# A change to a kernel

A Trainium2 kernel in raw Bass. Each change is traced through the code before it is run; then its result is given, and at the end why.

## The inputs

From the reference program:

~~~python
D_MODEL = 1024
BATCH = 1
SEQ = 512
DEPTH = 2
CHUNK = 64
N_MIXERS = 2
N_MLSTM = (DEPTH + 1) // 2
N_DIFF = DEPTH // 2
M_HEADS = 4
M_DK = D_MODEL // M_HEADS
M_DV = D_MODEL // M_HEADS
M_CONV = 4
M_IN_COLS = 2 * M_HEADS * M_DK + 2 * M_HEADS * M_DV + 2 * M_HEADS
D_HEADS = 8
D_HD = D_MODEL // (2 * D_HEADS)
D_VD = 2 * D_HD
D_IN_COLS = 3 * D_HEADS * D_VD
Q_BLOCK = 128
REL_BUCKETS = 32
REL_MAX_DIST = 128
D_FF = 2816
FFN_CONV = 3
LN_EPS = 1e-5
DEEPNORM_ALPHA = (2.0 * DEPTH) ** 0.25
DEEPNORM_BETA = (8.0 * DEPTH) ** -0.25
CTX_LEN = 256
GRID_W = 64
HEAD_DIM = 64
N_HEADS = D_MODEL // HEAD_DIM
CONV_CH = D_MODEL // 2
FOURIER_CH = D_MODEL // 2
FOURIER_GROUP = 64
CONV_WIDTH = 3
WIN_ROWS = 8
WIN_COLS = 16
D_FF_2 = 4 * D_MODEL
N_MOD = 6
EPS = 1e-6
_drawn_inputs = setup_inputs
def setup_inputs(seed=0):
    out = dict(first_inputs(seed))
    for name, value in second_inputs(seed + 1).items():
        if name != "x":
            out[name + "_2"] = value
    return out
def setup_inputs(seed=0):
    import zlib
    import numpy as np
    out = dict(_drawn_inputs(seed))
    spreads = {}
    factors = {'m_conv_b': 8.0,
     'm_norm_g': 8.0,
     'd_norm_g': 8.0,
     'f_conv_b': 5.436,
     'ctx_2': 24.464,
     'norm_mix_g_2': 5.683,
     'norm_mlp_g_2': 37.688,
     'na_q_g_2': 200.0,
     'na_k_g_2': 200.0,
     'na_rpb_2': 200.0,
     'c_ctx_2': 8.0,
     'na_w_qkv_2': 8.0,
     'na_w_out_2': 8.0}
    for name, (base, spread) in spreads.items():
        noise = np.random.default_rng([zlib.crc32(name.encode()), seed]).standard_normal(out[name].shape)
        drawn = base * np.exp(spread * noise) if base else spread * noise
        out[name] = __import__('jax').numpy.asarray(drawn.astype(out[name].dtype))
    for name, factor in factors.items():
        out[name] = (out[name] * factor).astype(out[name].dtype)
    return out
~~~

## The kernel

This version passes the check below. Parts that the changes do not touch are left out, as marked.

~~~python
from contextlib import ExitStack
import numpy as np
import concourse.bass as bass
from concourse import mybir
F32 = mybir.dt.float32
F32R = mybir.dt.float32r
ALU = mybir.AluOpType
ACT = mybir.ActivationFunctionType
AX = mybir.AxisListType.X
ds = bass.ds
P = 128
D = 1024
KT = D // P
T = 512
C = 256
TC = T + C
# ... lines 17 to 21 left out
MH, DK = 4, 256
DH, DHD = 8, 64
NH, NHD = 16, 64
GRID = 64
ROWS = T // GRID
# ... lines 27 to 33 left out
    phases, j0, kinds, adas = [], 0, {}, [16]
    def add(kind, n, layer, src, fill, nk=KT, ctx=False, ada=None, **more):
        nonlocal j0
        phases.append(dict(kind=kind, n=n, layer=layer, src=src, fill=fill, nk=nk, ctx=ctx, ada=ada,
                           j0=j0, seen=kinds.get(kind, 0), **more))
# ... lines 39 to 51 left out
            add("up", 2 * tiles, layer, "u", u_fill, ada=up_ada, group=g)
# ... lines 53 to 79 left out
    at, n = {}, 0
# ... lines 81 to 84 left out
        at[name] = (n, n + width)
        n += width
    return at, n
COL, NPRM = columns()
def ada_width(a):
    return 2 if 96 <= a < 164 else 1
def flat(ap):
    return ap.rearrange("p a n -> p (a n)")
class Steps:
    def __init__(self, engine, semaphore):
        self.engine, self.semaphore, self.count, self.offset = engine, semaphore, 0, 0
    def link(self, instruction):
        instruction.then_inc(self.semaphore, 1)
        self.count += 1
        self.engine.wait_ge(self.semaphore, self.offset + self.count)
# ... lines 100 to 104 left out
def at_least(engine, semaphore, value):
    if not (isinstance(value, int) and value <= 0):
        engine.wait_ge(semaphore, value)
def is_first(i):
    return isinstance(i, int) and i == 0
def rounds(engine, n, body, peel=False, steps=None, per=0):
    first = 0
    if peel:
        if steps:
            steps.enter(0, per)
        body(0)
        if steps:
            steps.leave(1)
        first = 1
    if n > first:
        with engine.Fori(first, n) as i:
            if steps:
                steps.enter(i - first if first else i, per)
            body(i)
            if steps:
                steps.leave(n - first)
def build(nc, a, out, stage=8):
    with ExitStack() as stack:
        sem_made = {}
        def S(name):
            if name not in sem_made:
                sem_made[name] = stack.enter_context(nc.semaphore(name))
            return sem_made[name]
        KB = 1024
        base = (nc.sbuf_base + 511) // 512 * 512
        A_X = base
        A_CT = A_X + 16 * KB
        A_B = A_CT + 8 * KB
        A_Y = A_B + 48 * KB
        A_U = A_Y + 24 * KB
        A_W = A_U + 48 * KB
        A_RAW = A_W + 32 * KB
        A_ADA = A_RAW + 8 * KB
        A_T = A_ADA + 8 * KB
        A_C = A_T + 6 * KB
        def at(name, shape, offset, dtype=F32):
            return nc.alloc_sbuf_tensor_at(name, [P] + shape, dtype, offset=offset)
        XT = at("XT", [KT, T], A_X)
        CT = at("CT", [KT, C], A_CT)
# ... lines 149 to 154 left out
        ZS = at("ZS", [TC], A_U)
# ... lines 156 to 161 left out
        TT = at("TT", [2, TC], A_T)
        RS = at("RS", [TC], A_T)
        UF = at("UF", [KT, TC], A_Y)
        SQ = at("SQ", [KT, T], A_B)
# ... lines 166 to 168 left out
        IDENT = at("IDENT", [P], o); o += 512
        MEAN = at("MEAN", [P], o); o += 512
        HALF = at("HALF", [P], o); o += 512
# ... lines 172 to 182 left out
        SM = at("SM", [64], o); o += 256
        assert o <= nc.sbuf_usable_end, (o, nc.sbuf_usable_end)
        QK = at("QK", [16, T], A_B)
# ... lines 186 to 191 left out
        GM = at("GM", [3, T], A_B + 65 * KB)
# ... lines 193 to 195 left out
        PT = at("PT", [2, 4, T], A_U + 24 * KB)
        QD = at("QD", [16, T], A_B)
        VD = at("VD", [4, D], A_B + 32 * KB)
# ... lines 199 to 201 left out
        ZD = at("ZD", [3, 2, T], A_U + 32 * KB)
        PD = at("PD", [2, T], A_U + 24 * KB)
        PTD = at("PTD", [2, T], A_U + 28 * KB)
# ... lines 205 to 208 left out
        FTT = at("FTT", [4, TC], A_Y)
        OH2 = at("OH2", [KT, TC], A_B, F32R)
        OL2 = at("OL2", [KT, TC], A_B + 24 * KB, F32R)
        FG = at("FG", [6, 4, 2 * P], A_U)
        DCS = at("DCS", [2 * P], A_U + 24 * KB)
        DX = at("DX", [2, 4, T], A_U + 25 * KB)
        DC = at("DC", [2, 2, C], A_U + 41 * KB)
        QN = at("QN", [KT, T], A_CT)
        VN = at("VN", [9, D], A_B + 8 * KB)
        KN = at("KN", [KT, TC], A_B + 44 * KB)
        ON = at("ON", [4, D], A_U)
        ZN = at("ZN", [3, T], A_U + 40 * KB)
        PN = at("PN", [2, T], A_U + 20 * KB)
        PTN = at("PTN", [2, T], A_U + 24 * KB)
# ... lines 223 to 229 stand in the diff
        BANK += [stack.enter_context(nc.psum_tensor(f"bank{b}", [P, T], F32)) for b in range(4, 8)]
        def banks_of(p):
            return (0, 1, 4, 7) if p["layer"] < 2 else (0, 1)
# ... lines 233 to 235 left out
        def prm(name, i=0, n=1):
            c = COL[name][0]
            return PRM[:, ds(c + i, n)]
        block = stack.enter_context(nc.Block())
        phases = [p for p in PHASES]
        stop = {1: ("res", 0), 2: ("down", 0), 3: ("res", 1), 4: ("down", 1), 5: ("res2", 2), 6: ("down", 2),
                7: ("res2", 3), 8: ("down", 3)}[stage]
        last = max(n for n, p in enumerate(phases) if (p["kind"], p["layer"]) == stop)
        phases = phases[:last + 1]
        njobs = phases[-1]["j0"] + phases[-1]["n"]
        E_READY = {"u": "u_ready", "h": "h_ready", "o": "o_ready"}
# ... lines 247 to 253 stand in the diff
        hb = sqb = yb = gates = 0
        for p in PHASES:
            if p["kind"] in ("res", "res2") or (p["kind"] == "down" and p["group"] == 0):
# ... lines 257 to 261 left out
            if p["kind"] == "up":
# ... lines 263 to 281 left out
        def _(sp):
# ... lines 283 to 287 left out
            def load_ada(j, s):
                at_least(sp, S("ada_done"), j - 1)
                sp.dma_start(ADA[:, s], a["ast"][ds(j, 1)].rearrange("a p n -> (a p) n")).then_inc(S(f"ada_land{s}"), 16)
# ... lines 291 to 371 left out
        def ffn_gelu(act, j, half):
            act.wait_ge(S("bank_read"), j + 1)
            act.activation(TG[:, half], TG[:, half], ACT.Gelu).then_inc(S("gelu_done"), 1)
        def ffn_hi(act, tile, pair, half):
            act.wait_ge(S("ffn_prod"), pair + 1)
            act.activation(flat(Hh[:, ds(tile, 1), 0:T]), TA2[:, half], ACT.Copy).then_inc(S("h_hi"), 1)
# ... lines 378 to 398 left out
        def diff_exp(act, it):
            n_keys = P * (it % 4 + 1)
            act.wait_ge(S("d_max"), it + 1)
            for c in range(2):
                m, q = 8 + 4 * (it % 2) + c, 16 + 4 * (it % 2) + c
                act.activation(ZD[:, it % 3, c, 0:n_keys], ZD[:, it % 3, c, 0:n_keys], ACT.Exp, bias=SM[:, m:m + 1],
                               accum_out=SM[:, q:q + 1]).then_inc(S("d_exp"), 1)
        def diff_square(act, it):
            h, b = divmod(it, 4)
            act.wait_ge(S("d_o"), it + 1)
# ... lines 409 to 434 stand in the diff
                    act.wait_ge(S("n_exp"), it - 2)
                act.activation(ZN[:, it % 3, 256:512], BANK[2 + it % 2][:, 0:C], ACT.Copy).then_inc(S("n_zc"), 1)
            def numerators(it):
# ... lines 438 to 440 left out
                act.activation(PN[:, it % 2], ZN[:, it % 3], ACT.Exp, bias=SM[:, 8 + it % 2:9 + it % 2],
                               accum_out=SM[:, 16 + it % 2:17 + it % 2]).then_inc(S("n_exp"), 1)
# ... lines 443 to 481 left out
        def _(act):
# ... lines 483 to 513 left out
            def ln_act(p, idx):
# ... lines 515 to 520 left out
                for t in range(KT):
                    act.wait_ge(S("normed"), 8 * k + t + 1)
                    if idx == 3:
                        act.activation(XT[:, t], XT[:, t], ACT.Identity, bias=prm("ln_b", 8 * idx + t),
                                       scale=prm("ln_g", 8 * idx + t)).then_inc(S("x_done"), 1)
# ... lines 526 to 529 left out
            def rms_act(k, ctx):
# ... lines 531 to 536 left out
                for t in range(KT):
                    act.wait_ge(S("rms_normed"), 8 * k + t + 1)
                    for dst in (Uh, UF):
                        ins = act.activation(dst[:, t, 0:T], UF[:, t, 0:T], ACT.Identity, bias=B2[:, t, 0:1], scale=G2[:, t, 0:1])
                        if ctx:
                            ins = act.activation(dst[:, t, T:TC], UF[:, t, T:TC], ACT.Identity, bias=B2[:, t, 1:2],
                                                 scale=G2[:, t, 1:2])
                    ins.then_inc(S("uf_done"), 1)
            def epilogue(i, p, u):
                kind = p["kind"]
                j = i * 4 + (p["j0"] + u)
                jj = i * 4 + (p["seen"] + u)
                jl = i * 4 + u
                bank, cbank = bank_of(p, u), BANK[2 + u % 2]
                if kind == "qk":
                    act.wait_ge(S("bank_read"), j + 1)
                    act.activation(flat(QK[:, ds(jl, 1)]), TT[:, u % 2, 0:T], ACT.Silu).then_inc(S("silu_done"), 1)
                elif kind in ("v", "na_v"):
                    act.wait_ge(S("pe_job"), j + 1)
                    at_least(act, S("v_turned" + kind), jj - 1)
                    if kind == "v":
                        act.activation(TT[:, u % 2, 0:T], bank[:], ACT.Copy).then_inc(S("bank_read"), 1)
                    else:
# ... lines 560 to 565 stand in the diff
                elif kind == "qkcopy":
                    act.wait_ge(S("pe_job"), j + 1)
                    act.activation(flat(QD[:, ds(jl, 1)]), bank[:], ACT.Copy).then_inc(S("bank_read"), 1)
                elif kind == "up":
                    half, pair = u // 2, i * 2 + (p["seen"] // 2 + u // 2)
                    act.wait_ge(S("pe_job"), j + 1)
                    at_least(act, S("h_ready"), pair - 1)
                    w, b = ffn_conv(p, i, u)
                    act.activation((TG if u % 2 else TA2)[:, half], bank[:], ACT.Identity, bias=b, scale=w(2))\
                        .then_inc(S("tap_done"), 1)
                    if not (is_first(i) and half == 0):
# ... lines 577 to 580 left out
                elif kind == "mlp_up":
# ... lines 582 to 584 left out
                    ins = act.activation(TT[:, u % 2, 0:T], bank[:], ACT.Relu)
                    if p["ctx"]:
                        ins = act.activation(TT[:, u % 2, T:TC], cbank[:, 0:C], ACT.Relu)
                    ins.then_inc(S("relu_done"), 1)
                    act.wait_ge(S("bank_read"), j + 1)
                    act.activation(flat(Hh[:, ds(jl, 1), 0:w]), TT[:, u % 2, 0:w], ACT.Copy).then_inc(S("h_hi2"), 1)
                elif kind == "res" or (kind == "down" and p["group"] == 0 and p["layer"] < 2):
# ... lines 592 to 594 left out
                    act.activation(TT[:, u % 2, 0:T], bank[:], ACT.Copy, scale=gate_of(jl)).then_inc(S("bank_read"), 1)
                elif kind == "res2" or (kind == "down" and p["last"] and p["layer"] == 2):
                    sq = i * 4 + (p["sqbase"] + u)
                    act.wait_ge(S("x_tile"), sq + 1)
                    ins = act.activation(TT[:, 1, 0:T], flat(XT[:, ds(jl, 1)]), ACT.Square)
                    if p["ctx"]:
                        ins = act.activation(TT[:, 1, T:TC], flat(CT[:, ds(jl, 1)]), ACT.Square)
                    ins.then_inc(S("x_sq"), 1)
                elif kind == "ab":
                    act.wait_ge(S("pe_job"), j + 1)
                    if u == 0:
                        at_least(act, S("ab_prod"), i)
                        act.activation(AXT[:, 0:T], bank[:], ACT.Copy)
                        act.activation(AXT[:, T:TC], cbank[:, 0:C], ACT.Copy).then_inc(S("bank_read"), 1)
                    elif u == 2:
                        act.wait_ge(S("bank_read"), j + 1)
                        act.activation(flat(OH2[:, ds(i, 1), 0:T]), ACV[:, 1:1 + T], ACT.Copy)
                        act.activation(flat(OH2[:, ds(i, 1), T:TC]), ACV[:, T + 2:T + 2 + C], ACT.Copy).then_inc(S("ab_hi"), 1)
                    elif u == 3:
                        act.activation(flat(FTT[:, ds(i, 1), 0:T]), bank[:], ACT.Copy)
                        act.activation(flat(FTT[:, ds(i, 1), T:TC]), cbank[:, 0:C], ACT.Copy).then_inc(S("bank_read"), 1)
                elif kind in ("na_q", "na_k"):
                    act.wait_ge(S("pe_job"), j + 1)
                    dst = QN if kind == "na_q" else KN
                    ins = act.activation(dst[:, ds(jl, 1), 0:T].rearrange("p a (w r) -> p (a r) w", r=ROWS),
                                         bank[:].rearrange("p (r w) -> p r w", r=ROWS), ACT.Copy)
# ... lines 621 to 626 stand in the diff
                if p["ada"] == 96:
                    act.wait_ge(S("ada_done"), 96)
                    for w in range(2):
# ... lines 630 to 638 left out
                if first(p, "res", 0):
                    act.wait_ge(S("pe_job"), p["j0"])
# ... lines 641 to 652 left out
                    act.activation(RSC[:, 0:16], SS[:, 0:16], ACT.Sqrt, scale=1.0 / DK, bias=prm("eps5")).then_inc(S("m_root"), 1)
# ... lines 654 to 656 left out
                if first(p, "res", 1):
# ... lines 658 to 662 left out
                    act.activation(SM[:, 2:4], SM[:, 0:2], ACT.Exp).then_inc(S("lam_exp"), 1)
# ... lines 664 to 756 left out
        def diff_pe(pe):
            pe.wait_ge(S("bank_read"), D_J_END)
            pe.wait_ge(S("v_out"), 16)
            def scores(it):
                h, b = divmod(it, 4)
                for c in range(2):
                    if it >= 2:
                        pe.wait_ge(S("strip_used"), it - 1)
                    mm = pe.matmul(BANK[2 * (it % 2) + c][:, 0:P * (b + 1)], QD[64 * c:64 * c + 64, h, b * P:(b + 1) * P],
                                   QD[64 * c:64 * c + 64, 8 + h, 0:P * (b + 1)], start=True, stop=True)
                mm.then_inc(S("d_score"), 1)
            def turn(it):
# ... lines 769 to 772 left out
                for s in range(b + 1):
                    mm = pe.transpose(BANK[4 + it % 2][:, s * P:(s + 1) * P], PD[:, it % 2, s * P:(s + 1) * P], IDENT[:])
                mm.then_inc(S("d_turned"), 1)
            def av(it):
# ... lines 777 to 780 left out
                for s in range(b + 1):
                    mm = pe.matmul(BANK[6 + it % 2][:, 0:P], PTD[:, it % 2, s * P:(s + 1) * P], VD[:, s, h * P:(h + 1) * P],
                                   start=s == 0, stop=s == b)
                mm.then_inc(S("d_av"), 1)
# ... lines 785 to 795 left out
        def fourier_pe(pe):
            pe.wait_ge(S("bank_read"), F_J_END)
            pe.wait_ge(S("dft_land"), 48)
            for it in range(12):
# ... lines 800 to 802 left out
                for q in range(2):
                    mm = pe.matmul(BANK[4 + it % 4][:, q * 256:(q + 1) * 256], FTT[:, 2 * half + q, i_ * P:(i_ + 1) * P],
                                   DCS[:], start=True, stop=True)
                mm.then_inc(S("f_first"), 1)
            pe.wait_ge(S("f_g_act"), 6)
            pe.wait_ge(S("f_g_dve"), 6)
            for t in range(4):
                if t >= 2:
                    pe.wait_ge(S("f_lo"), t - 1)
                for tiles, tok0, mats, bank, w in ((4, 0, DX, 4 + 2 * (t % 2), T), (2, 4, DC, 5 + 2 * (t % 2), C)):
                    for i_ in range(tiles):
                        for q in range(2):
                            mm = pe.matmul(BANK[bank][:, 0:w], FG[:, tok0 + i_, t, q * P:(q + 1) * P], mats[:, q, i_],
                                           start=i_ == 0 and q == 0, stop=i_ == tiles - 1 and q == 1)
                mm.then_inc(S("f_second"), 1)
# ... lines 818 to 832 stand in the diff
                r = slice(64 * (h % 2), 64 * (h % 2) + 64)
                if it >= 2:
                    pe.wait_ge(S("n_zc"), it - 1)
                    pe.wait_ge(S("nz_done"), it - 1)
                q = QN[r, h // 2, b * P:(b + 1) * P]
                pe.matmul(BANK[it % 2][:, 0:256], q, KN[r, h // 2, NA_KEY0[b]:NA_KEY0[b] + 256], start=True, stop=True)
                pe.matmul(BANK[2 + it % 2][:, 0:C], q, KN[r, h // 2, T:TC], start=True, stop=True).then_inc(S("n_score"), 1)
            def turn(it):
# ... lines 841 to 843 left out
                for s in range(4):
                    mm = pe.transpose(BANK[4 + it % 2][:, s * P:(s + 1) * P], PN[:, it % 2, s * P:(s + 1) * P], IDENT[:])
                mm.then_inc(S("n_turned"), 1)
            def av(it):
# ... lines 848 to 853 left out
                for s, tile in enumerate((v0, v1, 7, 8)):
                    mm = pe.matmul(BANK[6 + it % 2][:, 0:NHD], PTN[:, it % 2, s * P:(s + 1) * P],
                                   VN[:, tile, h * NHD:(h + 1) * NHD], start=s == 0, stop=s == 3)
                mm.then_inc(S("n_av"), 1)
# ... lines 858 to 869 left out
        def _(pe):
            pe.wait_ge(S("gate_lo"), 1)
            for k in range(KT):
                pe.wait_ge(S("u_ready"), k + 1)
                for m, (w, x) in enumerate(((GWh, Uh), (GWh, Ul), (GWl, Uh))):
                    mm = pe.matmul(BANK[2][:], w[:, k], x[:, k, 0:T], start=k == 0 and m == 0, stop=k == KT - 1 and m == 2)
            mm.then_inc(S("gates_pe"), 1)
            def v_turn(i, p, u):
                kind = p["kind"]
                j = i * 4 + (p["j0"] + u)
                jj = i * 4 + (p["seen"] + u)
                pe.wait_ge(S("bank_read"), j + 1)
                if kind == "v":
                    at_least(pe, S("v_out"), jj - 1)
                    for b in range(4):
# ... lines 885 to 894 stand in the diff
                    pe.wait_ge(S("lo_done"), j + 1)
                    at_least(pe, S("bank_read"), j + 1 - len(banks_of(p)))
# ... lines 897 to 902 stand in the diff
                            mm = pe.matmul(bank_of(p, u)[:], w[:, u, k], x[:, k, 0:T], start=st and m == 0, stop=en and m == 2)
                            if p["ctx"]:
                                mm = pe.matmul(BANK[2 + u % 2][:, 0:C], w[:, u, k], x[:, k, T:TC],
                                               start=st and m == 0, stop=en and m == 2)
                    mm.then_inc(S("pe_job"), 1)
                    if p["kind"] in ("v", "na_v") and not (u == 0 and is_first(i)):
                        v_turn(i, p, u - 1)
            def ln_pe(idx):
                pe.wait_ge(S("z_sum"), idx + 1)
                pe.matmul(BANK[5][:], MEAN[:], ZS[:, 0:T], start=True, stop=True).then_inc(S("mean_sum"), 1)
                for t in range(KT):
                    pe.wait_ge(S("squared"), 8 * idx + t + 1)
                    mm = pe.matmul(BANK[6][:], MEAN[:], SQ[:, t], start=t == 0, stop=t == KT - 1)
                mm.then_inc(S("var_sum"), 1)
            def rms_pe(k, ctx):
                pe.wait_ge(S("zsq_sum"), k)
                mm = pe.matmul(BANK[5][:], MEAN[:], ZS[:, 0:T], start=True, stop=True)
                if ctx:
                    mm = pe.matmul(BANK[6][:, 0:C], MEAN[:], ZS[:, T:TC], start=True, stop=True)
                mm.then_inc(S("ms_sum"), 1)
            for n, p in enumerate(phases):
                if first(p, "v", 0):
                    pe.wait_ge(S("const_land"), 16 * 4)
                    pe.wait_ge(S("gate_rows"), 1)
                    for q in range(2):
                        for b in range(4):
                            mm = pe.transpose(BANK[2][:, 16 * q + 4 * b:16 * q + 4 * b + 4], GM[0:4, 1 + q, b * P:(b + 1) * P],
                                              IDENT[0:4, 0:4])
                    mm.then_inc(S("gate_cols_pe"), 1)
                if first(p, "res", 0):
                    mlstm_pe(pe)
                if first(p, "res", 1):
                    diff_pe(pe)
                if first(p, "res2", 2):
# ... lines 937 to 943 stand in the diff
                if what and what[0] == "ln":
                    ln_pe(what[1])
                    if what[1] == 3 and p is not phases[-1]:
                        for t in range(KT):
                            pe.wait_ge(S("sq0"), t + 1)
                            pe.matmul(BANK[5][:], MEAN[:], UF[:, t, 0:T], start=t == 0, stop=t == KT - 1)
                            mm = pe.matmul(BANK[6][:, 0:C], MEAN[:], UF[:, t, T:TC], start=t == 0, stop=t == KT - 1)
                        mm.then_inc(S("ms_sum"), 1)
                elif what and p is not phases[-1]:
                    rms_pe(what[1], what[2])
        @block.vector
        def _(dve):
# ... lines 956 to 1029 left out
            def conv(dst, bank, taps, weight, bias, begun=False):
                if not begun:
                    link(dve.tensor_scalar(dst, bank[:], weight(taps - 1), bias, ALU.mult, ALU.add))
                for back in range(1, taps):
                    ins = dve.scalar_tensor_tensor(out=dst[:, back:T], in0=bank[:, 0:T - back], scalar=weight(taps - 1 - back),
# ... lines 1035 to 1048 left out
            def residual(i, p, u, bank, cbank):
                jl, j = i * 4 + u, i * 4 + (p["j0"] + u)
                dve.wait_ge(S("pe_job"), j + 1)
                ins = dve.scalar_tensor_tensor(out=flat(XT[:, ds(jl, 1)]), in0=bank[:], scalar=gate_of(jl),
                                               in1=flat(XT[:, ds(jl, 1)]), op0=ALU.mult, op1=ALU.add)
                if p["ctx"]:
                    ins = dve.scalar_tensor_tensor(out=flat(CT[:, ds(jl, 1)]), in0=cbank[:, 0:C], scalar=gate_of(jl, 1),
                                                   in1=flat(CT[:, ds(jl, 1)]), op0=ALU.mult, op1=ALU.add)
                ins.then_inc(S("bank_read"), 1)
                dve.wait_ge(S("bank_read"), j + 1)
# ... lines 1059 to 1064 left out
            def epilogue(i, p, u):
# ... lines 1066 to 1071 left out
                if kind == "qk":
                    dve.wait_ge(S("pe_job"), j + 1)
                    at_least(dve, S("silu_done"), jj - 1)
                    conv(TT[:, u % 2, 0:T], bank, 4, lambda k: PRM[:, ds(i * 16 + (COL["mconv_w"][0] + 4 * u + k), 1)],
                         prm("mconv_b", jl))
                elif kind == "v":
                    dve.wait_ge(S("v_turnedv"), jj + 1)
                    src = BANK[5 + u % 2][:].rearrange("p (b n) -> p b n", b=4)
                    if p["layer"] == 0:
                        head, half = i * 2 + u // 2, u % 2
                        dst = VX[:, :, ds(head, 1), half * P:(half + 1) * P].rearrange("p b a n -> p b (a n)")
# ... lines 1083 to 1089 stand in the diff
                        dve.tensor_copy(VN[:, 4 * q:4 * q + n, ds(jl * P, P)],
                                        BANK[5 + q][:, 0:n * P].rearrange("p (b n) -> p b n", b=n)).then_inc(S("vn_out"), 1)
                elif kind == "up":
                    half, pair = u // 2, i * 2 + (p["seen"] // 2 + u // 2)
                    dve.wait_ge(S("tap_done"), jj + 1)
                    conv((TG if u % 2 else TA2)[:, half], bank, 3, *ffn_conv(p, i, u), begun=True)
                    if not (is_first(i) and half == 0):
# ... lines 1097 to 1100 left out
                elif kind == "mlp_up":
                    dve.wait_ge(S("relu_done"), jj + 1)
                    ins = dve.scalar_tensor_tensor(out=TT[:, u % 2, 0:T], in0=bank[:], scalar=0.0, in1=TT[:, u % 2, 0:T],
                                                   op0=ALU.max, op1=ALU.mult)
                    if p["ctx"]:
                        ins = dve.scalar_tensor_tensor(out=TT[:, u % 2, T:TC], in0=cbank[:, 0:C], scalar=0.0, in1=TT[:, u % 2, T:TC],
                                                       op0=ALU.max, op1=ALU.mult)
                    ins.then_inc(S("bank_read"), 1)
# ... lines 1109 to 1121 left out
                elif kind == "ab":
                    if u == 1:
                        dve.wait_ge(S("pe_job"), j + 1)
                        dve.wait_ge(S("bank_read"), j)
                        link(dve.tensor_tensor(APR[:, 1:1 + T], AXT[:, 0:T], bank[:], ALU.mult))
                        dve.tensor_tensor(APR[:, T + 2:T + 2 + C], AXT[:, T:TC], cbank[:, 0:C], ALU.mult).then_inc(S("bank_read"), 1)
                        dve.wait_ge(S("bank_read"), j + 1)
# ... lines 1129 to 1135 left out
                    elif u == 2:
                        dve.wait_ge(S("pe_job"), j + 1)
                        link(dve.tensor_tensor(ACV[:, 1:1 + T], ACV[:, 1:1 + T], bank[:], ALU.mult))
                        dve.tensor_tensor(ACV[:, T + 2:T + 2 + C], ACV[:, T + 2:T + 2 + C], cbank[:, 0:C], ALU.mult)\
                            .then_inc(S("bank_read"), 1)
                        dve.wait_ge(S("ab_hi"), i + 1)
                        link(dve.tensor_tensor(flat(OL2[:, ds(i, 1), 0:T]), ACV[:, 1:1 + T],
                                               flat(OH2[:, ds(i, 1), 0:T]).bitcast(F32), ALU.subtract))
                        link(dve.tensor_tensor(flat(OL2[:, ds(i, 1), T:TC]), ACV[:, T + 2:T + 2 + C],
# ... lines 1145 to 1154 stand in the diff
                    dve.wait_ge(S("x_done"), 8 * (2 * p["layer"] + (p["kind"] == "down")))
                w = 2 if p["layer"] == 2 else 1
                link(dve.tensor_scalar(GATE[:, :, 0:w], mod(p["layer"], p["gate"], 0, w), 1.0 if p["layer"] < 2 else 0.0, None, ALU.add))
# ... lines 1158 to 1182 left out
            def rms(k, layer, vec, idx, ctx):
# ... lines 1184 to 1191 left out
                for t in range(KT):
                    ins = dve.tensor_tensor(UF[:, t, 0:T], XT[:, t], RS[:, 0:T], ALU.mult)
                    if ctx:
                        ins = dve.tensor_tensor(UF[:, t, T:TC], CT[:, t], RS[:, T:TC], ALU.mult)
# ... lines 1196 to 1241 left out
            def diff_dve():
# ... lines 1243 to 1298 left out
                for t in range(KT + 1):
                    if t < KT:
# ... lines 1301 to 1303 left out
                        dve.tensor_scalar(TT[:, t % 2, 0:T], BANK[4 + t % 4][:], SM[:, 32 + t:33 + t], None, ALU.mult).then_inc(S("d_out"), 1)
                    if t >= 1:
                        dve.wait_ge(S("o_hi"), 8 + t)
                        dve.tensor_tensor(OL[:, t - 1], TT[:, (t - 1) % 2, 0:T], OH[:, t - 1].bitcast(F32), ALU.subtract)\
                            .then_inc(S("o_ready"), 1)
            def fourier_dve():
# ... lines 1310 to 1314 left out
                for t in range(4):
                    dve.wait_ge(S("f_hi"), t + 1)
                    link(dve.tensor_tensor(OL2[:, 4 + t, 0:T], BANK[4 + 2 * (t % 2)][:], OH2[:, 4 + t, 0:T].bitcast(F32), ALU.subtract))
                    dve.tensor_tensor(OL2[:, 4 + t, T:TC], BANK[4 + 2 * (t % 2) + 1][:, 0:C], OH2[:, 4 + t, T:TC].bitcast(F32),
                                      ALU.subtract).then_inc(S("f_lo"), 1)
# ... lines 1320 to 1333 stand in the diff
                    if b == 0:
                        dve.wait_ge(S("nbias_done"), h + 1)
                    if it >= 3:
# ... lines 1337 to 1341 left out
                    dve.tensor_reduce(SM[:, 8 + it % 2:9 + it % 2], ZN[:, it % 3], AX, ALU.max, negate=True).then_inc(S("n_max"), 1)
# ... lines 1343 to 1369 left out
            for n, p in enumerate(phases):
                if first(p, "res", 0):
                    mlstm_dve()
                if first(p, "res", 1):
                    dve.wait_ge(S("v_out"), 16)
                    dve.sem_inc(S("d_begin"), 1)
                    diff_dve()
# ... lines 1377 to 1382 stand in the diff
                    fourier_dve()
                if first(p, "res2", 3):
                    neighbourhood_dve()
                if p["j0"] and p["kind"] in ("qk", "up", "mlp_up", "down", "res", "res2"):
                    dve.wait_ge(S("bank_read"), p["j0"])
                if "gates" in p:
                    before_res(p)
                if p["kind"] in ("res", "res2") or (p["kind"] == "down" and p["last"]):
# ... lines 1391 to 1473 left out
    prm = np.zeros((P, NPRM), f)
# ... lines 1475 to 1539 left out
~~~

## The check

Each version is built for the chip and then run in the instruction-level simulator with its race detector on. The run must end, and the outputs must be finite and agree with the reference within bounds. A version can fail by a data race, a semaphore race, a deadlock, NaN or inf, wrong values, a read of memory that it has not written, or a refusal by the build. The simulator fills memory that was never written with NaN and refuses most reads of bytes that still belong to an earlier tile.

## Change 1, to the kernel above

~~~diff
--- before.py
+++ after.py
@@ -223,7 +223,8 @@
         NST = at("NST", [2, 384], A_U + 28 * KB)
         NBM = at("NBM", [2, 3, 256], A_U + 31 * KB)
         NMK = at("NMK", [3, 256], A_U + 37 * KB)
-        NSQ = at("NSQ", [TC], A_U + 40 * KB)
+        NSQ = at("NSQ", [TC], A_B + 68 * KB)
+        NRS = at("NRS", [2, TC], A_ADA)
         BANK = [stack.enter_context(nc.psum_tensor(f"bank{b}", [P, T], F32)) for b in range(2)]
         JUNK = stack.enter_context(nc.psum_tensor("junk", [P, 2 * T], F32))
         BANK += [JUNK[:, 0:T], JUNK[:, T:2 * T]]
@@ -247,7 +248,7 @@
         def gate_of(tile, w=0):
             return GATE[:, ds(tile, 1), w:w + 1].rearrange("p a b -> p (a b)")
         def peeled(p):
-            return p["j0"] == 0 or (p["seen"] == 0 and p["kind"] in ("v", "up", "na_v", "res"))
+            return p["j0"] == 0 or (p["seen"] == 0 and p["kind"] in ("v", "up", "na_k", "na_v", "res"))
         def first(p, kind, layer):
             return p["kind"] == kind and p["layer"] == layer and not (p.get("group") or 0)
         NA_J_END = next((p["j0"] for p in PHASES if first(p, "res2", 3)))
@@ -409,26 +410,23 @@
             at_least(act, S("d_sq"), it - 1)
             act.activation(TT[:, it % 2, 0:P], ON[:, b, h * P:(h + 1) * P], ACT.Square,
                            accum_out=SS[:, 8 * b + h:8 * b + h + 1]).then_inc(S("d_sq"), 1)
+        def head_norm_act(act, i, u, s0):
+            src, w = (KN, TC) if s0 else (QN, T)
+            step = i * 4 + (s0 + u)
+            at_least(act, S("n_ms"), step)
+            act.activation(NSQ[:, 0:w], flat(src[:, ds(i * 4 + u, 1), 0:w]), ACT.Square).then_inc(S("n_sq"), 1)
+            act.wait_ge(S("n_ms"), step + 1)
+            at_least(act, S("n_scaled"), step - 1)
+            ins = act.activation(NRS[:, u % 2, 0:T], BANK[4][:], ACT.Sqrt, bias=prm("eps6"))
+            if s0:
+                ins = act.activation(NRS[:, u % 2, T:TC], BANK[7][:, 256:512], ACT.Sqrt, bias=prm("eps6"))
+            ins.then_inc(S("n_root"), 1)
         def neighbourhood_act(act, steps):
             act.wait_ge(S("pe_job"), NA_J_END)
             act.dma_start(NMK[:], a["nmask"]).then_inc(S("nmask_land"), 16)
             for h in range(2):
                 load_nstrip(act, h)
-            for n in range(2 * KT):
-                t, isk = n % KT, n // KT
-                src, w = (KN, TC) if isk else (QN, T)
-                if n == 0:
-                    act.wait_ge(S("bank_read"), NA_J_END)
-                if n >= 1:
-                    act.wait_ge(S("n_ms"), n)
-                act.activation(NSQ[:, 0:w], src[:, t, 0:w], ACT.Square).then_inc(S("n_sq"), 1)
-                act.wait_ge(S("n_ms"), n + 1)
-                if n >= 2:
-                    act.wait_ge(S("n_scaled"), n - 1)
-                ins = act.activation(TT[:, n % 2, 0:T], BANK[4 + 2 * (n % 2)][:], ACT.Sqrt, bias=prm("eps6"))
-                if isk:
-                    ins = act.activation(TT[:, n % 2, T:TC], BANK[5 + 2 * (n % 2)][:, 0:C], ACT.Sqrt, bias=prm("eps6"))
-                ins.then_inc(S("n_root"), 1)
+            act.wait_ge(S("bank_read"), NA_J_END)
             def context_scores(it):
                 act.wait_ge(S("n_score"), it + 1)
                 if it >= 3:
@@ -560,6 +558,7 @@
                         act.activation(TT[:, u % 2, 0:T].rearrange("p (w r) -> p r w", r=ROWS),
                                        bank[:].rearrange("p (r w) -> p r w", r=ROWS), ACT.Copy)
                         act.activation(TT[:, u % 2, T:TC], cbank[:, 0:C], ACT.Copy).then_inc(S("bank_read"), 1)
+                        head_norm_act(act, i, u, 8)
                 elif kind == "gate_o":
                     act.wait_ge(S("pe_job"), j + 1)
                     act.activation(flat(OS[:, ds(jl, 1)]), bank[:], ACT.Sigmoid).then_inc(S("bank_read"), 1)
@@ -621,6 +620,8 @@
                     if kind == "na_k":
                         ins = act.activation(flat(KN[:, ds(jl, 1), T:TC]), cbank[:, 0:C], ACT.Copy)
                     ins.then_inc(S("bank_read"), 1)
+                    if kind == "na_k":
+                        head_norm_act(act, i, u, 0)
             for n, p in enumerate(phases):
                 if p["kind"] in ("v", "gate_o", "qkcopy", "down", "ab", "na_q", "na_k", "na_v"):
                     act.wait_ge(S("bank_read"), p["j0"])
@@ -818,15 +819,6 @@
         def neighbourhood_pe(pe):
             pe.wait_ge(S("bank_read"), NA_J_END)
             pe.wait_ge(S("vn_out"), 24)
-            for n in range(2 * KT):
-                isk = n // KT
-                if n >= 2:
-                    pe.wait_ge(S("n_root"), n - 1)
-                pe.wait_ge(S("n_sq"), n + 1)
-                mm = pe.matmul(BANK[4 + 2 * (n % 2)][:], HALF[:], NSQ[:, 0:T], start=True, stop=True)
-                if isk:
-                    mm = pe.matmul(BANK[5 + 2 * (n % 2)][:, 0:C], HALF[:], NSQ[:, T:TC], start=True, stop=True)
-                mm.then_inc(S("n_ms"), 1)
             pe.wait_ge(S("n_scaled"), 16)
             def scores(it):
                 h, b = divmod(it, 4)
@@ -885,10 +877,21 @@
                         mm = pe.transpose(BANK[5 + u % 2][:, b * P:(b + 1) * P], TT[:, u % 2, b * P:(b + 1) * P], IDENT[:])
                 else:
                     at_least(pe, S("vn_out"), 3 * jj)
+                    pe.wait_ge(S("n_root"), i * 4 + (8 + u + 1))
                     starts = NA_VTILES + (T, T + P)
                     for b, s0 in enumerate(starts):
                         mm = pe.transpose(BANK[5 + b // 4][:, (b % 4) * P:(b % 4 + 1) * P], TT[:, u % 2, s0:s0 + P], IDENT[:])
                 mm.then_inc(S("v_turned" + kind), 1)
+            def head_norm_pe(i, p, u):
+                isv = p["kind"] == "na_v"
+                step = i * 4 + (8 * isv + u)
+                pe.wait_ge(S("n_sq"), step + 1)
+                at_least(pe, S("n_root"), step)
+                mm = pe.matmul(BANK[4][:], HALF[:], NSQ[:, 0:T], start=True, stop=True)
+                if isv:
+                    at_least(pe, S("vn_out"), i * 12 + 3 * u)
+                    mm = pe.matmul(BANK[7][:, 256:512], HALF[:], NSQ[:, T:TC], start=True, stop=True)
+                mm.then_inc(S("n_ms"), 1)
             def stream(i, p):
                 for u in range(4):
                     j = i * 4 + (p["j0"] + u)
@@ -897,6 +900,8 @@
                     ready = S(E_READY[p["src"]])
                     xh, xl = {"u": (Uh, Ul), "h": (Hh, Hl), "o": (OH2, OL2) if p["layer"] == 2 else (OH, OL)}[p["src"]]
                     for k in range(p["nk"]):
+                        if k == 5 and p["kind"] in ("na_k", "na_v") and not (u == 0 and is_first(i)):
+                            head_norm_pe(i, p, u - 1)
                         pe.wait_ge(ready, p["fill"] + k + 1)
                         st, en = k == 0, k == p["nk"] - 1
                         for m, (w, x) in enumerate(((WH, xh), (WH, xl), (WL, xh))):
@@ -937,7 +942,9 @@
                     fourier_pe(pe)
                 if first(p, "res2", 3):
                     neighbourhood_pe(pe)
-                rounds(pe, p["n"] // 4, lambda i, p=p: stream(i, p), peel=peeled(p) or p["kind"] in ("v", "na_v"))
+                rounds(pe, p["n"] // 4, lambda i, p=p: stream(i, p), peel=peeled(p) or p["kind"] in ("v", "na_v", "na_k"))
+                if p["kind"] in ("na_k", "na_v"):
+                    head_norm_pe(p["n"] // 4 - 1, p, 3)
                 if p["kind"] in ("v", "na_v"):
                     v_turn(p["n"] // 4 - 1, p, 3)
                 what = norm_after(p)
@@ -1083,7 +1090,10 @@
                     else:
                         dst = VD[:, :, ds(jl * P, P)]
                     dve.tensor_copy(dst, src).then_inc(S("v_out"), 1)
+                elif kind == "na_k":
+                    head_norm_dve(i, u, 0)
                 elif kind == "na_v":
+                    head_norm_dve(i, u, 8)
                     dve.wait_ge(S("v_turnedna_v"), jj + 1)
                     for q in range(3):
                         n = 4 if q < 2 else 1
@@ -1145,10 +1155,17 @@
                                                flat(OH2[:, ds(i, 1), T:TC]).bitcast(F32), ALU.subtract))
                         dve.sem_inc(S("ab_lo"), 1)
                         dve.sem_inc(S("o_ready"), 1)
+            def head_norm_dve(i, u, s0):
+                src, w = (KN, TC) if s0 else (QN, T)
+                dve.wait_ge(S("n_root"), i * 4 + (s0 + u + 1))
+                link(dve.reciprocal(NRS[:, u % 2, 0:w], NRS[:, u % 2, 0:w]))
+                tile = flat(src[:, ds(i * 4 + u, 1), 0:w])
+                dve.scalar_tensor_tensor(out=tile, in0=tile, scalar=prm("kg") if s0 else SM[:, 40:41], in1=NRS[:, u % 2, 0:w],
+                                         op0=ALU.mult, op1=ALU.mult).then_inc(S("n_scaled"), 1)
             def links(p):
                 kind = p["kind"]
                 ends = kind in ("res", "res2") or (kind == "down" and p["last"] and p["layer"] < 3)
-                return {"qk": 3 * 4, "up": 4, "ab": 4 + 3}.get(kind, 4 if ends else 0)
+                return {"qk": 3 * 4, "up": 4, "ab": 4 + 3, "na_k": 4, "na_v": 4}.get(kind, 4 if ends else 0)
             def before_res(p):
                 dve.wait_ge(S("ada_evac"), 12 * (p["layer"] + 1))
                 if p["layer"] < 2 and (p["kind"] == "down" or p["layer"] == 1):
@@ -1320,14 +1337,6 @@
                     dve.wait_ge(S("f_lo"), t + 1)
                     dve.sem_inc(S("o_ready"), 1)
             def neighbourhood_dve():
-                link(dve.tensor_scalar(SM[:, 40:41], prm("qg"), NHD ** -0.5, None, ALU.mult))
-                for n in range(2 * KT):
-                    t, isk = n % KT, n // KT
-                    src, w = (KN, TC) if isk else (QN, T)
-                    dve.wait_ge(S("n_root"), n + 1)
-                    link(dve.reciprocal(TT[:, n % 2, 0:w], TT[:, n % 2, 0:w]))
-                    dve.scalar_tensor_tensor(out=src[:, t, 0:w], in0=src[:, t, 0:w], scalar=prm("kg") if isk else SM[:, 40:41],
-                                             in1=TT[:, n % 2, 0:w], op0=ALU.mult, op1=ALU.mult).then_inc(S("n_scaled"), 1)
                 def logits(it):
                     h, b = divmod(it, 4)
                     dve.wait_ge(S("n_score"), it + 1)
@@ -1377,6 +1386,8 @@
                 if first(p, "v", 0):
                     dve.wait_ge(S("gate_cols_pe"), 1)
                     dve.tensor_copy(COLS[:], BANK[2][:, 0:32]).then_inc(S("gate_cols"), 1)
+                if p["kind"] == "na_k":
+                    link(dve.tensor_scalar(SM[:, 40:41], prm("qg"), NHD ** -0.5, None, ALU.mult))
                 if first(p, "ab", 2):
                     link(dve.memset(APR[:], 0.0))
                 if first(p, "res2", 2):
~~~

### Trace

1. The hunks, in order.
   - NSQ moves from A_U + 40 KB to A_B + 68 KB. NRS `[2, TC]` is new at A_ADA.
   - `peeled` gains "na_k".
   - `head_norm_act` is new: NSQ, NRS, BANK[4], BANK[7], and semaphores n_ms, n_sq, n_scaled, n_root. The loop in `neighbourhood_act` goes; a `bank_read` wait stays.
   - ACT calls it after the na_v copy (s0 = 8, KN) and after the na_k copy (s0 = 0, QN).
   - The PE loop over 2*KT goes. `v_turn` gains an n_root wait. `head_norm_pe` is called at k == 5 of the following job and once after the rounds.
   - DVE gains `head_norm_dve` in na_k and na_v, four links per round for both kinds, and the SM[:, 40:41] product moves to the start of na_k.

2. NSQ bytes. KN spans A_B + 44 KB to A_B + 68 KB (8 × 3072 bytes). NSQ takes A_B + 68 to 71 KB, which is A_Y + 20 to 23 KB. VN ends at A_B + 44 KB. NSQ therefore touches only the tail of UF, tiles 6 and 7. Could UF still be read? Each q, k or v job waits `pe.wait_ge(ready, p["fill"] + k + 1)` for all eight tiles, and the first NSQ write follows a na_k `pe_job`. KN already takes the first 20 KB of UF at the same point. The old NSQ place would fall in the A_U region during the streams; the new one does not.

3. NRS bytes. 2 × 3072 = 6 KB inside the 8 KB at A_ADA. ADA is loaded by `sp.dma_start(ADA[:, s], ...)` behind `ada_done`. Are those loads and their reads over before na_k? Printed: layer 3's residual needs `ada_evac` 48, so everything ends by res2; the phase list that places the jobs is left out. Nothing printed puts an ada job in na_k or na_v, and nothing printed shows that none is there. This stays open as the residual risk.

4. ACT, na_k, first trips. i = 0, u = 0: step 0, `at_least(n_ms, 0)` emits nothing, QN tile 0 is squared, n_sq = 1, then a wait for n_ms 1. QN was written in na_q by this engine; the phase head `act.wait_ge(S("bank_read"), p["j0"])` orders that. u = 2: step 2, n_ms ≥ 2 frees NSQ; n_scaled ≥ 1 means step 0 left NRS slot 0. i = 1, u = 3: step 7, n_scaled ≥ 6 frees slot 1, last used by step 5. na_v starts at step 8, slot 0, n_scaled ≥ 7, so step 6 is done. Parity of step and u agree. KN is complete at na_v's `bank_read` wait.

5. Symbolic i. Would step − 1 be negative in a loop that begins at i = 0? `peeled` now covers na_k with seen 0, and na_v was covered; the loops then begin at i = 1.

6. PE. na_k, job u = 1, k = 5: `head_norm_pe(0, p, 0)` waits n_sq 1, writes BANK[4], n_ms = 1. At i = 1, u = 0 the call has u = −1: step 4 − 1 = 3, right. After the rounds: i = 1, u = 3, step 7. na_v gives steps 8 to 15. Total 16, matching `pe.wait_ge(S("n_scaled"), 16)`. `at_least(n_root, step)` keeps BANK[4] until the former Sqrt has read it.

7. Banks. Layer 3 streams use BANK 0 and 1, with context in 2 and 3, so the inserted matmuls leave the open groups' banks alone. The Trainium skill's PSUM page says that a first matmul clears written bits over its whole 2 KiB bank on its quadrants, so BANK[7] needs care: the ninth transpose of `v_turn` uses columns 0:128, the sum uses 256:512. No accumulation spans the two, since each is one write.

8. BANK[7] collisions. Could DVE read tile u − 1 in BANK[7] while PE writes the sum of tile u? `at_least(pe, S("vn_out"), i * 12 + 3 * u)`: u = 1 gives 3, tile 0 read in full; i = 1, u = −1 gives 9, tiles 0 to 2 read before tile 3's sum; last is 12 + 9 = 21. Could ACT read the sum while PE transposes? `pe.wait_ge(S("n_root"), i * 4 + (8 + u + 1))` sits in `v_turn`; tile 0 needs 9, which follows step 8's last Sqrt. The skill's collision rule by bank and quadrant is kept on each pair. ACT and DVE never read BANK[7] together, since the DVE read comes after that transpose.

9. DVE. `wait_ge(n_root, step + 1)`, a linked reciprocal, then the in-place product. n_root is on the last Sqrt, so both halves of NRS are written; for QN only 0:T is read. ACT's square of the same tile preceded its sum. One link per u gives 4 per round, matching the new `links` entries. SM[:, 40:41] is linked before na_k's rounds, and na_v uses `kg`.

10. Cycle of waits? na_v trip u = 1: PE job 1 at k = 5 needs n_sq 9, from ACT after job 0; ACT then waits n_ms 9, given there; DVE scales step 8, then waits for v_turn(0) after job 1, which needs n_root 9. Nothing closes a loop. Before the head norm ACT has already incremented bank_read, so PE's bank wait is free.

11. New lookahead. ACT in na_k now waits on job u + 1 reaching k = 5, which needs that job's weights (`lo_done`). Who splits the weights, and how far ahead of the epilogue, is left out. The passing na_v epilogue already has DVE wait for a transpose issued after job u + 1, so DVE's lookahead is at least one job; for ACT the line is not printed. No printed line puts ACT behind.

12. Removed waits. The old PE loop ended with `n_scaled` 16, which stays, along with `vn_out` 24, so BANK 4 to 7 are free before `turn` and `av`. ACT keeps `bank_read` NA_J_END. TT is no longer used for roots, so na_v's TT slots stay guarded by `v_turned` alone. ZN no longer shares bytes with NSQ.

13. Operands. The views `flat(src[:, ds(...), 0:w])` merge a size-1 dim with a contiguous run. ACT and DVE take [P, w] SBUF tiles, ACT's Sqrts also PSUM inputs (`BANK[4]`, `BANK[7]`), and PE writes at most 512 columns in one bank. All are legal.

14. Weighing. No printed line gives a fault. The riskiest visible access is BANK[7], shared by sums and transposes, closed by the `vn_out` and `n_root` waits. The unseen schedule of ADA against NRS could give a data race, and ACT's lookahead a hang; neither is shown. The forecast is a pass.

Verdict before the run: it passes the check (chance of passing: 70 in 100).

### Result

The version passed the check.

## Why change 1 passed

A near version failed with a data race:

~~~text
PsumBankConflict: PSUM bank conflict (core 0): Activation READ(bank7) and the earlier PE WRITE(bank7) both use PSUM bank 7, partitions 0-31, and nothing orders them: the earlier instruction is PE instruction #10765 and engine Activation is only synchronized with PE instructions through #10764.
Prior Instruction I-16169 :  PE Matmult wait:S[n_scaled]>=11 out=[dt.float32@bank7_set:[[512, 128], [1, 512]]] in=[dt.float32@QN_115_set:[[4096, 128], [1, 512]], dt.float32@HALF_72_set:[[128, 128], [1, 128]]] start_tensor_calc=True stop_tensor_calc=True tile_size=(128, 128) tile_position=(0, 0) 
[cut]
~~~

From that version to this one (the hunks that bear on the fault; 10 others are left out):

~~~diff
--- before.py
+++ after.py
@@ -410,4 +411,15 @@
             act.activation(TT[:, it % 2, 0:P], ON[:, b, h * P:(h + 1) * P], ACT.Square,
                            accum_out=SS[:, 8 * b + h:8 * b + h + 1]).then_inc(S("d_sq"), 1)
+        def head_norm_act(act, i, u, s0):
+            src, w = (KN, TC) if s0 else (QN, T)
+            step = i * 4 + (s0 + u)
+            at_least(act, S("n_ms"), step)
+            act.activation(NSQ[:, 0:w], flat(src[:, ds(i * 4 + u, 1), 0:w]), ACT.Square).then_inc(S("n_sq"), 1)
+            act.wait_ge(S("n_ms"), step + 1)
+            at_least(act, S("n_scaled"), step - 1)
+            ins = act.activation(NRS[:, u % 2, 0:T], BANK[4][:], ACT.Sqrt, bias=prm("eps6"))
+            if s0:
+                ins = act.activation(NRS[:, u % 2, T:TC], BANK[7][:, 256:512], ACT.Sqrt, bias=prm("eps6"))
+            ins.then_inc(S("n_root"), 1)
         def neighbourhood_act(act, steps):
             act.wait_ge(S("pe_job"), NA_J_END)
@@ -415,19 +427,5 @@
             for h in range(2):
                 load_nstrip(act, h)
-            for n in range(2 * KT):
-                t, isk = n % KT, n // KT
-                src, w = (KN, TC) if isk else (QN, T)
-                if n == 0:
-                    act.wait_ge(S("bank_read"), NA_J_END)
-                if n >= 1:
-                    act.wait_ge(S("n_ms"), n)
-                act.activation(NSQ[:, 0:w], src[:, t, 0:w], ACT.Square).then_inc(S("n_sq"), 1)
-                act.wait_ge(S("n_ms"), n + 1)
-                if n >= 2:
-                    act.wait_ge(S("n_scaled"), n - 1)
-                ins = act.activation(TT[:, n % 2, 0:T], BANK[4 + 2 * (n % 2)][:], ACT.Sqrt, bias=prm("eps6"))
-                if isk:
-                    ins = act.activation(TT[:, n % 2, T:TC], BANK[5 + 2 * (n % 2)][:, 0:C], ACT.Sqrt, bias=prm("eps6"))
-                ins.then_inc(S("n_root"), 1)
+            act.wait_ge(S("bank_read"), NA_J_END)
             def context_scores(it):
                 act.wait_ge(S("n_score"), it + 1)
@@ -819,16 +820,4 @@
             pe.wait_ge(S("bank_read"), NA_J_END)
             pe.wait_ge(S("vn_out"), 24)
-            for n in range(2 * KT):
-                isk = n // KT
-                if n >= 2:
-                    pe.wait_ge(S("n_root"), n - 1)
-                pe.wait_ge(S("n_sq"), n + 1)
-                mm = pe.matmul(BANK[4 + 2 * (n % 2)][:], HALF[:], NSQ[:, 0:T], start=True, stop=True)
-                if isk:
-                    mm = pe.matmul(BANK[5 + 2 * (n % 2)][:, 0:C], HALF[:], NSQ[:, T:TC], start=True, stop=True)
-                mm.then_inc(S("n_ms"), 1)
-            pe.wait_ge(S("n_scaled"), 11)
-            for _ in range(10):
-                pe.matmul(BANK[7][:], HALF[:], QN[:, 0], start=True, stop=True)
             pe.wait_ge(S("n_scaled"), 16)
             def scores(it):
@@ -889,8 +878,19 @@
                 else:
                     at_least(pe, S("vn_out"), 3 * jj)
+                    pe.wait_ge(S("n_root"), i * 4 + (8 + u + 1))
                     starts = NA_VTILES + (T, T + P)
                     for b, s0 in enumerate(starts):
                         mm = pe.transpose(BANK[5 + b // 4][:, (b % 4) * P:(b % 4 + 1) * P], TT[:, u % 2, s0:s0 + P], IDENT[:])
                 mm.then_inc(S("v_turned" + kind), 1)
+            def head_norm_pe(i, p, u):
+                isv = p["kind"] == "na_v"
+                step = i * 4 + (8 * isv + u)
+                pe.wait_ge(S("n_sq"), step + 1)
+                at_least(pe, S("n_root"), step)
+                mm = pe.matmul(BANK[4][:], HALF[:], NSQ[:, 0:T], start=True, stop=True)
+                if isv:
+                    at_least(pe, S("vn_out"), i * 12 + 3 * u)
+                    mm = pe.matmul(BANK[7][:, 256:512], HALF[:], NSQ[:, T:TC], start=True, stop=True)
+                mm.then_inc(S("n_ms"), 1)
             def stream(i, p):
                 for u in range(4):
~~~

The easiest break is BANK[7], which now holds both a norm sum (columns 256:512, PE write, ACT Sqrt read) and the ninth transpose (columns 0:128, PE write, DVE copy). By the Trainium skill's PSUM page, accesses by two engines collide by bank and quadrant even on disjoint columns, so each PE write needs the previous reader finished.

`pe.wait_ge(S("n_root"), i * 4 + (8 + u + 1))` holds tile u's transposes until its last Sqrt is done: 9 for tile 0, 16 for tile 7. `at_least(pe, S("vn_out"), i * 12 + 3 * u)` holds the next sum until DVE has copied the bank out.

The near version lacked such a wait. After its sums PE ran `pe.wait_ge(S("n_scaled"), 11)` and ten matmuls into `BANK[7][:]`. The sum of n = 15 waits for `n_root` 14 and `n_sq` 16, and ACT's Sqrt of `BANK[5 + 2 * (n % 2)]`, bank 7 at n = 15, comes after that sum, so it could still be pending; `n_scaled` 11 covers only n = 0 to 10. The message names PE #10765 carrying `S[n_scaled]>=11`, and ACT synchronized only through #10764. By its wait and its operands `QN` and `HALF`, #10765 is the first filler; #10764 is likely the sum with `n_ms` 16. The passing version has neither that loop nor the filler. With the `n_scaled` 16 wait there, all sixteen roots are done before `scores`.

On a chip. No chip run of this version is shown, and a pass in the simulator leaves that open.

The trace in hindsight. The forecast was right. Step 8 decided it: it names BANK[7], the transpose against ACT's read of the sum, and both closing waits; its counts (9 for tile 0; 3, 9 and 21 on `vn_out`) recount. One step is false: step 2 says that NSQ touches only the tail of UF, but `GM = at("GM", [3, T], A_B + 65 * KB)` runs to A_B + 71 KB, so NSQ lies on the end of GM as well. The printed read of GM, in the transposes before layer 0's `v` phase, comes long before na_k, so the forecast does not change. Step 3 left the ADA loads against NRS open, and step 11 left ACT's lookahead open, both resting on left-out lines; the pass settles both for the simulated run, without showing the lines. Step 5 partly rests on left-out lines too, since the ACT and DVE calls of `rounds` are not printed.

To carry over. When sums are moved into a PSUM bank that other work shares, check before each PE write that its wait counts the last reader of the whole bank, whichever columns that reader takes; a count that covers only earlier rounds leaves the latest read open.
